# A change to a kernel

A Trainium2 kernel in Tile for eight cores. Each change is traced through the code before it is run; then its result is given, and at the end why.

## The inputs

From the reference program:

~~~python
D_MODEL = 1024
BATCH = 1
SEQ = 512
DEPTH = 2
GRID_W = 64
CTX_LEN = 256
N_MIXERS = 2
N_HEADS = 16
N_KV_HEADS = 4
HEAD_DIM = 64
GROUP = N_HEADS // N_KV_HEADS
Q_WIDTH = N_HEADS * HEAD_DIM
KV_WIDTH = N_KV_HEADS * HEAD_DIM
WINDOW = 128
BLOCK = 128
SPAN = BLOCK + 2 * WINDOW
ROPE_BASE = 10000.0
AXIS_DIM = HEAD_DIM // 2
FOURIER_GROUPS = 4
FOURIER_GROUP_CH = D_MODEL // FOURIER_GROUPS
D_FF = 2816
N_MOD = 9
LN_EPS = 1e-5
ALPHA = (2.0 * DEPTH) ** 0.25
BETA = (8.0 * DEPTH) ** -0.25
NEG_INF = -1e30
N_ATTN_LAYERS = (DEPTH + N_MIXERS - 1) // N_MIXERS
N_FOURIER_LAYERS = (DEPTH + N_MIXERS - 2) // N_MIXERS
kernel_name = "hybrid_window_sink_gqa_fnet_macaron_deepnorm"
_drawn_inputs = setup_float32
def setup_float32(seed: int = 0) -> dict:
    key = jax.random.key(0)
    ks = jax.random.split(key, 16)
    def nrm(k, shape, s):
        return jax.random.normal(k, shape, jnp.float32) * s
    qkv_w = Q_WIDTH + 2 * KV_WIDTH
    return {
        "x": nrm(ks[0], (BATCH, SEQ, D_MODEL), 1.0),
        "c": nrm(ks[1], (BATCH, D_MODEL), 1.0),
        "ctx": nrm(ks[2], (BATCH, CTX_LEN, D_MODEL), 1.0),
        "c_ctx": nrm(ks[3], (D_MODEL,), 1.0),
        "mod_w": nrm(ks[4], (DEPTH, D_MODEL, N_MOD * D_MODEL), D_MODEL ** -0.5),
        "mod_b": nrm(ks[5], (DEPTH, N_MOD * D_MODEL), 0.02),
        "ln_g": 1.0 + nrm(ks[6], (DEPTH, 3, D_MODEL), 0.02),
        "ln_b": nrm(ks[7], (DEPTH, 3, D_MODEL), 0.02),
        "ffn_wi": nrm(ks[8], (DEPTH, 2, D_MODEL, 2 * D_FF), D_MODEL ** -0.5),
        "ffn_wo": nrm(ks[9], (DEPTH, 2, D_FF, D_MODEL), BETA * D_FF ** -0.5),
        "attn_wqkv": nrm(ks[10], (N_ATTN_LAYERS, D_MODEL, qkv_w), D_MODEL ** -0.5),
        "attn_bqkv": nrm(ks[11], (N_ATTN_LAYERS, qkv_w), 0.02),
        "attn_wo": nrm(ks[12], (N_ATTN_LAYERS, Q_WIDTH, D_MODEL), BETA * Q_WIDTH ** -0.5),
        "attn_sink": nrm(ks[13], (N_ATTN_LAYERS, N_HEADS), 1.0),
        "fourier_wo": nrm(ks[14], (N_FOURIER_LAYERS, D_MODEL, D_MODEL), BETA * D_MODEL ** -0.5),
    }
def setup_float32(seed=0):
    import zlib
    import numpy as np
    out = dict(_drawn_inputs(seed))
    spreads = {}
    factors = {'mod_b': 4.112, 'attn_bqkv': 8.0, 'attn_sink': 8.0}
    for name, (base, spread) in spreads.items():
        noise = np.random.default_rng([zlib.crc32(name.encode()), seed]).standard_normal(out[name].shape)
        drawn = base * np.exp(spread * noise) if base else spread * noise
        out[name] = __import__('jax').numpy.asarray(drawn.astype(out[name].dtype))
    for name, factor in factors.items():
        out[name] = (out[name] * factor).astype(out[name].dtype)
    return out
def setup_inputs():
    return {k: jnp.asarray(v).astype(jnp.bfloat16) for k, v in setup_float32(0).items()}
~~~

## The kernel

This version passes the check below. Parts that the changes do not touch are left out, as marked.

~~~python
import math
import ml_dtypes
import numpy as np
import concourse.bass as bass
import concourse.tile as tile
from concourse import mybir
BF = mybir.dt.bfloat16
F32 = mybir.dt.float32
I32 = mybir.dt.int32
ACT = mybir.ActivationFunctionType
ALU = mybir.AluOpType
AX = mybir.AxisListType
ENG = mybir.EngineType
GROUPS = [list(range(8))]
CORES = ("core_a", "core_b", "hbm")
ALPHA = 4.0 ** 0.25
EPS = 1e-5
NEG = -1e30
FJ = [(0, 128), (128, 128), (256, 96)]
def input_shard_spec():
    return {
        "c": (None, CORES),
# ... lines 23 to 28 stand in the diff
    ident = np.eye(128, dtype=np.float32)
    row, col = np.arange(128)[:, None], np.arange(128)[None, :]
    upper = np.where(col > row, NEG, 0.0)
    lower = np.where(col < row, NEG, 0.0)
    sels = []
    for h in range(2):
        sel = np.zeros((128, 128), np.float32)
# ... lines 36 to 41 left out
        sels.append(sel)
    small = np.concatenate([ident, upper, lower] + sels, axis=1).astype(bf)
    pos = np.arange(512)
    inv = 10000.0 ** (-np.arange(0, 32, 2) / 32.0)
    d = np.arange(64)
    ang = np.where((d < 32)[:, None], (pos // 64)[None, :], (pos % 64)[None, :]) * inv[d % 16][:, None]
# ... lines 48 to 60 stand in the diff
    csl = csl.reshape(2, 4, 128, 512).transpose(2, 0, 1, 3).reshape(128, 4096).astype(bf)
    return small, rope, csg, csl
def kernel(tc, ins, outs):
    nc = tc.nc
    out = outs[0]
    small_np, rope_np, csg_np, csl_np = _tables()
    small_d = nc.inline_tensor(small_np, name="tab_small")
    rope_d = nc.inline_tensor(rope_np, name="tab_rope")
    csg_d = nc.inline_tensor(csg_np, name="tab_csg")
    csl_d = nc.inline_tensor(csl_np, name="tab_csl")
    pending = []
    def pump(inst, n=1):
        for _ in range(n):
            if not pending:
                return
            for d in pending.pop(0)():
                tc.add_manual_dep(
                    d.ins, inst.ins.name,
                    mybir.DependencyInfo(mybir.DependencyClass.Sync, mybir.DependencyReason.DATA),
                    reason="spread the loads",
                )
    with (
        tc.sbuf_pool(name="const", bufs=1) as cp,
        tc.sbuf_pool(name="wts", bufs=2) as wp,
        tc.sbuf_pool(name="work", bufs=2) as wk,
        tc.psum_pool(name="psum", bufs=1) as pp,
    ):
        def mm_bank(shape, dt=F32):
            return pp.tile(shape, dt, name="mm", tag="mm", bufs=7)
# ... lines 90 to 96 stand in the diff
        whole = [(0, 2), (2, 2)]
        rs_buf = {k: [cp.tile([128, 1024], BF, name=f"rs_{k[0]}_{i}")[:] for i in range(2)] for k in whole + [(4, 2)]}
        ag_buf = {k: [cp.tile([128, 1024], BF, name=f"ag_{k[0]}_{i}")[:] for i in range(2)] for k in whole + [(4, 2)]}
        for d in (rs_buf, ag_buf):
# ... lines 101 to 112 stand in the diff
        ):
            sems = list(col.sems)
            def exchange(dst, src, **kw):
                sem = sems.pop(0)
                inc = col.remote_dma_broadcast_einops(dst, src, remote_sem=sem, **kw)
                col.wait_inc(sem, inc, acquire=[dst])
            cc = cp.tile([128, 2], BF, name="cc")
            nc.sync.dma_start(out=modw[:, 0:2048], in_=ins["mod_w"][0, :, 0:2048])
            nc.scalar.dma_start(out=cc[:, 0:1], in_=ins["c"][0, :].unsqueeze(1))
            nc.scalar.dma_start(out=cc[:, 1:2], in_=ins["c_ctx"][:].unsqueeze(1))
# ... lines 123 to 131 left out
            nc.sync.dma_start(out=x_raw[:, 4, :], in_=ins["ctx"][0, 0:128])
            nc.sync.dma_start(out=x_raw[:, 5, :], in_=ins["ctx"][0, 128:256])
            nc.sync.dma_start(out=vec_raw[0:72, 0, :], in_=ins["mod_b"][0, :].rearrange("(k p) -> k p", p=128))
            pid = nc.sync.partition_id()
            pidg = nc.gpsimd.partition_id()
            wi_t, wo_t = {}, {}
            def load_ffn(k, l, i):
                si = ins["ffn_wi"][l, i].rearrange("(c p) f -> p c f", p=128)
                so = ins["ffn_wo"][l, i]
                def wi(t, off, c0, c1):
                    if k not in wi_t:
                        wi_t[k] = (wp.tile([128, 8, 352], BF, name="wa"), wp.tile([128, 8, 352], BF, name="wg"))
                    return [nc.sync.dma_start(out=wi_t[k][t][:, c0:c1, :],
                                              in_=si[:, c0:c1, bass.ds(pid * 352 + off, 352)])]
# ... lines 146 to 155 left out
            ls_i, ls_o = load_ffn(0, 0, 0)
            def load_mod(l, c0, c1):
                return [nc.sync.dma_start(out=modw[:, c0:c1], in_=ins["mod_w"][l, :, c0:c1])]
            wqkv = cp.tile([128, 8, 256], BF, name="wqkv")
            wsrc = ins["attn_wqkv"][0].rearrange("(c p) f -> p c f", p=128)
# ... lines 161 to 167 stand in the diff
                if not csl_box:
                    csl_box.append(cp.tile([128, 2, 4, 512], BF, name="csl", tag="x_raw"))
                return [nc.sync.dma_start(out=csl_box[0][:, i].rearrange("p b l -> p (b l)"),
                                          in_=csl_d[:, i * 2048:(i + 1) * 2048])]
            def load_attn_small():
                return [
                    nc.sync.dma_start(out=small[:, 128:640], in_=small_d[:, 128:640]),
                    nc.sync.dma_start(out=bqkv[:, 0:1], in_=ab[bass.ds(pid * 128, 128)].unsqueeze(1)),
                    nc.sync.dma_start(out=bqkv[0:64, 1:2], in_=ab[bass.ds((pid // 2) * 64 + 1024, 64)].unsqueeze(1)),
                    nc.sync.dma_start(out=bqkv[64:128, 1:2], in_=ab[bass.ds((pid // 2) * 64 + 1280, 64)].unsqueeze(1)),
                    nc.sync.dma_start(out=sink_b[:], in_=ins["attn_sink"][0:1, bass.ds(pid * 2, 2)].to_broadcast([128, 2])),
                    nc.sync.dma_start(out=rope[:], in_=rope_d[:, :]),
                ]
            def load_kv():
                return [
                    nc.sync.dma_start(out=wqkv[:, :, 128:192], in_=wsrc[:, :, bass.ds((pid // 2) * 64 + 1024, 64)]),
                    nc.sync.dma_start(out=wqkv[:, :, 192:256], in_=wsrc[:, :, bass.ds((pid // 2) * 64 + 1280, 64)]),
                ]
            def load_q():
# ... lines 187 to 193 stand in the diff
                                                       in_=src[r * 128:r * 128 + 256, :].rearrange("(r p) f -> p r f", p=128))]
                        for r in (0, 2, 4, 6)]
            ones = cp.tile([128, 128], BF, name="ones")
            nc.vector.memset(ones[:], 1.0 / 1024.0)
            pidv = nc.vector.partition_id()
            def warm(k):
                ps = mm_bank([128, 128])
                for _ in range(k):
                    nc.tensor.matmul(ps[:], ones[:], ones[:], start=True, stop=True)
            warm(30)
            sc = cp.tile([128, 2], BF, name="sc")
            nc.scalar.activation(sc[:], cc[:], ACT.Silu)
            vecs = cp.tile([128, 3, 96], F32, name="vecs")
            def vec_T(i, rows):
                ps = mm_bank([128, 128], BF)
                nc.tensor.transpose(ps[:, 0:rows], vec_raw[0:rows, i, :], ident[0:rows, 0:rows])
                (nc.scalar.copy if i == 1 else nc.vector.tensor_copy)(vecs[:, i, 0:rows], ps[:, 0:rows])
            modv = [cp.tile([128, 72, 2], F32, name="modv0"), cp.tile([128, 72, 1], F32, name="modv1")]
            def mods_mm(l, ps, off, k0, k1, nv):
                for k in range(k0, k1):
                    nc.tensor.matmul(ps[:, (k - off) * nv:(k - off + 1) * nv], modw[:, k * 128:(k + 1) * 128],
                                     sc[:, 0:nv], start=True, stop=True)
            def mods_send(l, k0, k1, rx, nv, ps=None):
                nk = k1 - k0
                if ps is None:
                    ps = mm_bank([128, nk * nv])
                    mods_mm(l, ps, k0, k0, k1, nv)
                tx = cp.tile([128, nk * nv], F32, name=f"mod_tx{l}_{k0}")
                cpy = (nc.scalar.copy if l else nc.vector.tensor_copy)(tx[:], ps[:])
                exchange(rx[:], tx[:], repeat="R p f -> S p R f")
                return cpy
            def mods_recv(l, k0, k1, rx, nv):
                nk = k1 - k0
                dst = modv[l][:, k0:k1, :]
                red = wk.tile([128, nk * nv], F32, name="mod_red")
                nc.vector.tensor_reduce(red[:], rx[:].rearrange("p r f -> p f r"), axis=AX.X, op=ALU.add)
                nc.vector.tensor_tensor(dst, red[:].rearrange("p (k v) -> p k v", v=nv),
                                        vecs[:, l, k0:k1].unsqueeze(2).to_broadcast([128, nk, nv]), op=ALU.add)
            def modvec(l, j, v=0):
                return modv[l][:, j * 8:(j + 1) * 8, v]
# ... lines 234 to 237 left out
            def prep_x(b0, first=None):
                for b in (b0, b0 + 1):
                    ps = mm_bank([128, 8, 128], BF)
# ... lines 241 to 246 left out
                    else:
                        nc.scalar.copy(xT[:, :, b, :], ps[:])
                for b in (b0, b0 + 1):
                    eng, p = (nc.vector, pidv) if first else (nc.gpsimd, pidg)
# ... lines 251 to 268 left out
            def ffn_down(n, gate, rs_dst, wo, hid, hooks, dve):
# ... lines 270 to 277 left out
                for half in range(2):
                    src = wk.tile([128, 8, 4, n], BF, name="rs_src", tag=f"rs_src{n}", bufs=3)
# ... lines 280 to 286 left out
            def ffn(wid, rhs, n, gate, rs_dst, hooks={}, loads=0, dve=(3, 7)):
                T = 8 * n
                wa, wg = wi_t[wid]
                wo = wo_t[wid]
                hid = wk.tile([128, 3, T], BF, name="hid", tag=f"hid{n}")
                run(hooks, "s")
                for j, (f0, m) in enumerate(FJ):
                    pg = mm_bank([128, T])
                    for c in range(8):
                        nc.tensor.matmul(pg[0:m, :], wg[:, c, f0:f0 + m], rhs(c), start=c == 0, stop=c == 7)
                    run(hooks, f"m{j}")
                    sg = wk.tile([128, T], BF, name="sg", tag=f"sg{n}")
                    nc.scalar.activation(sg[0:m, :], pg[0:m, :], ACT.Silu)
                    run(hooks, f"g{j}")
                    pa = mm_bank([128, T])
                    for c in range(8):
                        nc.tensor.matmul(pa[0:m, :], wa[:, c, f0:f0 + m], rhs(c), start=c == 0, stop=c == 7)
                    run(hooks, f"a{j}")
                    op = nc.vector.tensor_tensor(hid[0:m, j, :], pa[0:m, :], sg[0:m, :], op=ALU.mult)
                    if j == 0:
                        pump(op, loads)
                    run(hooks, f"h{j}")
                ffn_down(n, gate, rs_dst, wo, hid, hooks, dve)
            def sum_up(rx, n, xa, loads=0, pe=False):
                W = 4 * n
                def gather(i, z):
                    r = rx[i]
                    if pe and i == 1:
                        ps = mm_bank([128, 4, n])
                        for k in range(8):
                            nc.tensor.matmul(ps[:].rearrange("p c t -> p (c t)"), ident, r[:, k, :], start=k == 0, stop=k == 7)
                        op = nc.vector.tensor_tensor(z, ps[:], xa[:, 4:8], op=ALU.add)
                        pump(op, loads)
                        return
                    s1 = wk.tile([128, 4, W], BF, name="s1", tag=f"s1{n}")
                    op = nc.vector.tensor_tensor(s1[:], r[:, 0:4, :], r[:, 4:8, :], op=ALU.add)
                    if i == 1:
                        pump(op, loads)
                    s2 = wk.tile([128, 2, W], BF, name="s2", tag=f"s2{n}")
                    nc.vector.tensor_tensor(s2[:], s1[:, 0:2, :], s1[:, 2:4, :], op=ALU.add)
                    s3 = wk.tile([128, W], BF, name="s3", tag=f"s3{n}")
                    nc.vector.tensor_tensor(s3[:], s2[:, 0, :], s2[:, 1, :], op=ALU.add)
                    nc.vector.tensor_tensor(z, s3[:].rearrange("p (c t) -> p c t", c=4), xa[:, i * 4:i * 4 + 4], op=ALU.add)
                return gather
            def project(wo, rx, n, xa, gate, loads=0):
                def gather(i, z):
                    ps = mm_bank([128, 4, n])
                    for c in range(4):
                        o = (i * 4 + c) * 128
                        for r in range(8):
                            nc.tensor.matmul(ps[:, c, :], wo[:, r, o:o + 128], rx[:, r, :], start=r == 0, stop=r == 7)
                    t = wk.tile([128, 4, n], F32, name="gy", tag=f"gy{n}")
                    cs = slice(i * 4, i * 4 + 4)
                    op = nc.vector.tensor_tensor(t[:], ps[:], gate[:, cs].unsqueeze(2).to_broadcast([128, 4, n]), op=ALU.mult)
                    if i == 1:
# ... lines 342 to 347 stand in the diff
                zc = wk.tile([128, 8, n], F32, name="zc", tag=f"zc{n}")
                zg = wk.tile([128, 8, n], BF, name="zg", tag=f"zg{n}")
                box = {}
                H = [slice(0, 4), slice(4, 8)]
                def row(v, k=4):
                    return v[:].unsqueeze(1).to_broadcast([128, k, n])
                def col(v, cs=slice(0, 8)):
                    return v[:, cs].unsqueeze(2).to_broadcast([128, cs.stop - cs.start, n])
                def gather(i):
                    fetch(i, z[:, H[i]])
                    nc.scalar.activation(zz[:, H[i], 1, :], z[:, H[i]], ACT.Square)
# ... lines 359 to 363 left out
                def rdev():
                    G = prm[0]
                    mu, e2 = box["ps"][:, 0, :], box["ps"][:, 1, :]
                    v, t, y, m = (wk.tile([128, n], F32, name=f"ln_{k}", tag=f"ln_{k}{n}") for k in "vtym")
                    box["y"] = y
                    box["yb"] = wk.tile([128, n], BF, name="ln_yb", tag=f"ln_yb{n}")
                    nc.vector.tensor_copy(m[:], mu)
                    nc.vector.tensor_tensor(t[:], mu, m[:], op=ALU.mult)
                    nc.vector.tensor_tensor(zc[:, H[0]], z[:, H[0]], row(m), op=ALU.subtract)
                    nc.vector.scalar_tensor_tensor(v[:], e2, EPS, t[:], op0=ALU.add, op1=ALU.subtract)
                    nc.vector.tensor_tensor(zc[:, H[1]], z[:, H[1]], row(m), op=ALU.subtract)
                    nc.vector.tensor_scalar(v[:], v[:], EPS, None, op0=ALU.max)
                    nc.vector.tensor_tensor(zg[:, H[0]], zc[:, H[0]], col(G, H[0]), op=ALU.mult)
                    nc.vector.tensor_scalar(y[:].bitcast(I32), v[:].bitcast(I32), -0.5, 1597463007.0, op0=ALU.mult, op1=ALU.add)
                    nc.vector.tensor_tensor(zg[:, H[1]], zc[:, H[1]], col(G, H[1]), op=ALU.mult)
                    box["v"], box["t"] = v, t
                def refine():
                    v, t, y = box["v"], box["t"], box["y"]
                    nc.vector.tensor_tensor(t[:], y[:], y[:], op=ALU.mult)
                    nc.vector.tensor_tensor(t[:], t[:], v[:], op=ALU.mult)
                    nc.vector.scalar_tensor_tensor(t[:], t[:], -10.0 / 3.0, t[:], op0=ALU.add, op1=ALU.mult)
                    nc.vector.scalar_tensor_tensor(box["yb"][:], t[:], 5.0, y[:], op0=ALU.add, op1=ALU.mult)
                def apply():
                    t, y, B = box["t"], box["y"], prm[1]
                    for cs in H:
                        nc.vector.tensor_tensor(zg[:, cs], zg[:, cs], row(box["yb"]), op=ALU.mult)
                    for i, cs in enumerate(H):
                        h_out(i, zg[:, cs], B[:, cs])
                    if keep:
                        nc.vector.scalar_tensor_tensor(y[:], t[:], 5.0, y[:], op0=ALU.add, op1=ALU.mult)
                def update():
                    if keep:
                        nc.gpsimd.tensor_tensor(zc[:], zc[:], col(prm[2]), op=ALU.mult)
                        nc.gpsimd.tensor_tensor(zc[:], zc[:], row(box["y"], 8), op=ALU.mult)
                        nc.gpsimd.tensor_tensor(xa, zc[:], col(prm[3]), op=ALU.add)
                return lambda: gather(0), lambda: gather(1), stats, rdev, refine, apply, update
            def ln_ag(b0, nb, prm, fetch=None, loads=0, pe=False):
                n = nb * 16
                xa = xa_of(b0, nb)
                def h_out(i, hb, B):
                    h = wk.tile([128, 4, n], BF, name="h", tag=f"h{n}", bufs=4)
                    nc.vector.tensor_tensor(h[:], hb, B, op=ALU.add)
                    exchange(ag_buf[b0, nb][i], h[:].rearrange("p c t -> p (c t)"), repeat="R p f -> S p R f")
                return layer_norm(fetch or sum_up(rs_buf[b0, nb], n, xa, loads, pe), n, xa, prm, h_out)
            def ln_own(b0, nb, prm, wo, gate, loads=0):
                return ln_ag(b0, nb, prm, project(wo, ox_buf[b0, nb], nb * 16, xa_of(b0, nb), gate, loads))
            def hooked(steps, at=("s", "g0", "a1", "h1", "h1", "h2", "end"), extra={}):
                hooks = {k: list(v) for k, v in extra.items()}
                for p, f in zip(at, steps):
                    hooks.setdefault(p, []).append(f)
                return hooks
# ... lines 415 to 417 left out
            def ln_params(l, i, ml, mj, v, nm):
# ... lines 419 to 421 left out
                t = wk.tile([128, 8], F32, name="lnp_t")
                nc.vector.tensor_scalar(t[:], modvec(ml, 3 * mj + 1, v), 1.0, None, op0=ALU.add)
                nc.vector.tensor_tensor(p[:, 1], t[:], b, op=ALU.mult)
                nc.vector.scalar_tensor_tensor(p[:, 0], t[:], 0.375, g, op0=ALU.mult, op1=ALU.mult)
                nc.vector.tensor_tensor(p[:, 1], p[:, 1], modvec(ml, 3 * mj, v), op=ALU.add)
                nc.vector.tensor_copy(pb[:], p[:, 1].unsqueeze(2).to_broadcast([128, 8, 32]))
                nc.vector.tensor_scalar(p[:, 2], g, 0.375 * ALPHA, None, op0=ALU.mult)
                nc.vector.tensor_scalar(p[:, 3], b, ALPHA, None, op0=ALU.mult)
                return p[:, 0], pb[:], p[:, 2], p[:, 3]
            def half_gate(l, j, nm):
                t = cp.tile([128, 8], F32, name=f"gate_{nm}")
                nc.vector.tensor_scalar(t[:], modvec(l, 3 * j + 2), 0.5, None, op0=ALU.mult)
                return t[:]
            def xa_of(b0, nb):
                return XA[:, :, b0:b0 + nb, :].rearrange("p c b t -> p c (b t)")
            def ag_rhs(b0, nb, sub=None):
                t = [v.rearrange("p r (c b t) -> p c r b t", c=4, b=nb) for v in ag_buf[b0, nb]]
                if sub is None:
                    return lambda c: t[c // 4][:, c % 4]
                return lambda c: t[c // 4][:, c % 4, :, sub, :]
# ... lines 442 to 444 left out
            warm(8)
            vec_T(0, 72)
            prep_x(4, lambda: mods_recv(0, 0, 16, mod_rx[0], 2))
            def load_x(b):
                return [nc.sync.dma_start(out=x_raw[:, b:b + 2, :],
                                          in_=ins["x"][0, b * 128:b * 128 + 256, :].rearrange("(b p) d -> p b d", p=128))]
            def load_ln():
                return [nc.sync.dma_start(out=vec_raw[0:48, 2, :], in_=ins["ln_g"].rearrange("l i (k p) -> (l i k) p", p=128)),
                        nc.sync.dma_start(out=vec_raw[48:96, 2, :], in_=ins["ln_b"].rearrange("l i (k p) -> (l i k) p", p=128))]
            pending += [ls_i[1], lambda: load_mod(0, 2048, 3072), ls_i[2], ls_i[3], lambda: load_x(0)] + ls_o
            pump(cpy, len(pending))
            nc.vector.tensor_scalar(sc1[:], modv[0][:, 8:16, :], 1.0, None, op0=ALU.add)
            mod_x(4, 2, 1, "VAVGVAVV")
            warm(10)
            def load_vec1():
                return [nc.sync.dma_start(out=vec_raw[0:72, 1, :], in_=ins["mod_b"][1, :].rearrange("(k p) -> k p", p=128))]
            pending += [lambda i=i: load_mod(0, i * 1536, (i + 1) * 1536) for i in range(2, 6)]
# ... lines 462 to 471 stand in the diff
                v = xT[:, :, b0:b0 + nb, :].rearrange("p c b (r t) -> p c r b t", r=8)
                return lambda c: v[:, c]
            def gate_recv():
                mods_recv(0, 16, 24, mod_rx[1], 2)
                nc.vector.tensor_scalar(g_half[:], modv[0][:, 16:24, :], 0.5, None, op0=ALU.mult)
            prm = {}
            def params0():
                mods_recv(0, 24, 72, mod_rx[2], 2)
                prm["c_"] = ln_params(0, 0, 0, 1, 1, "c")
            def gate_send():
                pump(mods_send(0, 16, 24, mod_rx[1], 2), 6)
            ffn(0, rhs0(4, 2), 32, g_half[:, :, 1], rs_buf[4, 2], {
# ... lines 484 to 490 left out
            def layer_norm_late():
                prm["c"] = [None] * 4
                return ln_ag(4, 2, prm["c"], loads=6)
            def c_params():
                params0()
                prm["c"][:] = prm["c_"]
            def more_params():
                prm["f1"][:] = ln_params(0, 0, 0, 1, 0, "f1")
            def params_at():
                prm["at"] = ln_params(0, 1, 0, 2, 0, "at")
                prm["gate2"] = half_gate(0, 2, "f2")
            prm["f1"] = [None] * 4
            ffn(0, rhs0(0, 2), 32, g_half[:, :, 0], rs_buf[0, 2], {
# ... lines 504 to 507 left out
            ffn_b = (0, rhs0(2, 2), 32, g_half[:, :, 0], rs_buf[2, 2],
                     hooked(ln_ag(0, 2, prm["f1"], loads=5), extra={"h0": [params_at]}))
            bq = cp.tile([128, 2], F32, name="bq")
            nc.vector.tensor_scalar(bq[:, 0:1], bqkv[:, 0:1], 0.125, None, op0=ALU.mult)
# ... lines 512 to 523 left out
            nc.vector.tensor_scalar(slots[:, :, :, 2:4], sink_b[:].unsqueeze(1).unsqueeze(3).to_broadcast([128, 4, 2, 2]), -1.0, None, op0=ALU.mult)
            oT = {k: cp.tile([128, 8, k[1], 16], BF, name=f"oT_{k[0]}") for k in whole}
            evs = {}
            def qkv_mm(b0, nb, parts=(1, 0)):
                T = nb * 128
                rhs = ag_rhs(b0, nb)
                for which in (parts if b0 < 4 else (1,)):
                    ps = mm_bank([128, T])
                    for c in range(8):
                        nc.tensor.matmul(ps[:], wqkv[:, c, which * 128:(which + 1) * 128], rhs(c), start=c == 0, stop=c == 7)
                    ev = wk.tile([128, nb, 8, 16], BF, name=f"qkv_ev{which}", tag=f"qkv_ev{which}{nb}")
                    src = ps[:].rearrange("p (r b t) -> p b r t", r=8, b=nb)
                    lo = 0
                    if b0 >= 4:
                        lo = 64
                        nc.scalar.activation(kT[0:64, b0:b0 + nb, :].rearrange("p b (r t) -> p b r t", r=8), src[0:64], ACT.Identity,
                                             bias=bq[0:64, 1:2])
                    nc.scalar.activation(ev[lo:128], src[lo:128], ACT.Identity,
                                         bias=bq[lo:128, which:which + 1], scale=0.125 if which == 0 else 1.0)
                    evs[b0, which] = ev
            def values(b0, nb):
                ev = evs[b0, 1]
                pv = mm_bank([128, nb, 64], BF)
                for b in range(nb):
                    nc.tensor.transpose(pv[:, b, :], ev[64:128, b].rearrange("p r t -> p (r t)"), ident[64:128, 64:128])
                nc.scalar.copy(vt[:, b0:b0 + nb, 0:64], pv[:])
            def by_angle(b0, nb, which):
# ... lines 551 to 554 left out
                for i in range(2):
                    t = wk.tile([128, T], BF, name=f"rt{i}", tag=f"rt{i}{nb}")
                    nc.vector.tensor_tensor(t[0:m], ev, rope[0:m, i * 512 + b0 * 128:i * 512 + b0 * 128 + T], op=ALU.mult)
                    xs.append(t)
                evs[b0, which, 1] = xs
            def turned(b0, nb, h):
                m = 64 if h is None else 128
                xs = evs[b0, 1 if h is None else 0, 1]
                pr = mm_bank([64, nb * 128])
# ... lines 564 to 566 left out
                nc.scalar.copy(dst, pr[:].rearrange("p (b t) -> p b t", b=nb))
            def keys_of(b):
                return [4, 5] + [k for k in (b - 1, b, b + 1) if 0 <= k < 4]
            def ctx_max(b):
                pc = mm_bank([128, 2, 256])
                for h in range(2):
                    nc.tensor.matmul(pc[:, h, :], qT[:, b, h, :], kT[:, 4:6, :], start=True, stop=True)
                nc.vector.tensor_reduce(slots[:, b, :, 0], pc[:], axis=AX.X, op=ALU.max, negate=True)
            def win_max(b, win, slot):
                per = 1 if len(win) == 3 else 2
                for h0 in range(0, 2, per):
                    pw = mm_bank([128, per, len(win) * 128])
                    for h in range(h0, h0 + per):
                        for wi, kb in enumerate(win):
                            o = pw[:, h - h0, wi * 128:wi * 128 + 128]
                            if kb != b:
                                nc.tensor.matmul(o, ident, m_lo if kb < b else m_up, start=True, stop=False)
                            nc.tensor.matmul(o, qT[:, b, h, :], kT[:, kb, :], start=kb == b, stop=True)
                    nc.vector.tensor_reduce(slots[:, b, h0:h0 + per, slot], pw[:], axis=AX.X, op=ALU.max, negate=True)
# ... lines 586 to 592 stand in the diff
                row_max(b)
            probs = {}
            def neg_row(b):
                pm = mm_bank([65, 2, 128])
                for h in range(2):
                    nc.tensor.matmul(pm[:, h, :], negms[b][:, h, :], ident, start=True, stop=True)
                (nc.vector.tensor_copy if b == 1 else nc.scalar.copy)(qT[64:65, b], pm[64:65])
            def exp_scores(b):
                keys = keys_of(b)
                negm = negms[b]
                es = wk.tile([128, 2], F32, name="es")
                nc.vector.tensor_tensor(es[:], negm[:, :, 64], sink_b[:], op=ALU.add)
                qa = qT[:, b]
                PT = wk.tile([128, 5, 2, 128], BF, name="PT")
                for i0 in range(0, len(keys), 2):
                    grp = keys[i0:i0 + 2]
                    ps = mm_bank([128, 2, 256])
# ... lines 610 to 620 left out
            def weigh(b):
                PT, es = probs.pop(b)
                keys = keys_of(b)
                po = mm_bank([128, 2, 65])
# ... lines 625 to 627 left out
                den = wk.tile([128, 2], F32, name="den")
                nc.vector.tensor_tensor(den[:], es[:], po[:, :, 64], op=ALU.add)
                nc.vector.reciprocal(den[:], den[:])
                on = wk.tile([128, 2, 64], BF, name="on")
                nc.vector.tensor_tensor(on[:], po[:, :, 0:64], den[:].unsqueeze(2).to_broadcast([128, 2, 64]), op=ALU.mult)
                probs[b] = on
            def turn(b):
                on = probs.pop(b)
                pt = mm_bank([128, 128], BF)
                nc.tensor.transpose(pt[:], on[:].rearrange("p h d -> p (h d)"), ident)
                k = whole[b // 2]
# ... lines 639 to 644 stand in the diff
            ln3 = ln_ag(2, 2, prm["f1"], loads=2, pe=True)
            nc.scalar.preload_act_table(ACT.Exp)
            qkv_mm(0, 2)
            ln3[0]()
            ln3[1]()
            values(0, 2)
# ... lines 651 to 663 left out
            warm(16)
# ... lines 665 to 675 left out
            mod_ps = mm_bank([128, 72])
            mods_mm(1, mod_ps, 0, 0, 30, 1)
            values(2, 2)
# ... lines 679 to 684 left out
            turn(1)
            mods_send(1, 0, 72, mod_rx[3], 1, mod_ps)
            ln3[6]()
            scores_max(3)
            neg_row(2)
# ... lines 690 to 700 stand in the diff
            lna[5]()
            weigh(2)
            weigh(3)
# ... lines 704 to 709 stand in the diff
                prm["f2"][:] = ln_params(0, 2, 1, 0, 0, "f2")
                prm["gate1"] = half_gate(1, 0, "g1")
            def params2():
                prm["g1"][:] = ln_params(1, 0, 1, 1, 0, "g1")
            prm["f2"], prm["g1"] = [None] * 4, [None] * 4
            ffn(1, ag_rhs(0, 2), 32, prm["gate2"], rs_buf[0, 2],
                hooked(lnb, ("g0", "g0", "a0", "h0", "h0", "a1", "end"), {"d2": [params1]}), loads=3, dve=())
# ... lines 717 to 749 stand in the diff
                    f_ps[b0] = mm_bank([128, 256])
                for b in blocks:
                    for t in range(2):
                        nc.tensor.matmul(f_ps[b0][:], AB[:, b, t * 128:(t + 1) * 128], csl[:, t, b, b0 * 128:b0 * 128 + 256],
# ... lines 754 to 775 stand in the diff
            blb = cp.tile([128, 8, 32], BF, name="blb")
            nc.vector.tensor_copy(blb[:], lnrow("b", 1, 2).unsqueeze(2).to_broadcast([128, 8, 32]))
            gl, bl = gl[:], blb[:]
            dft_ch(2, 2)
            dft_seq(0, (2, 3))
# ... lines 781 to 788 stand in the diff
            lnb[1]()
            warm(46)
            lna[6]()
            def ln_out(b0, nb, pe=False):
                n = nb * 16
                xa = xa_of(b0, nb)
                h = wk.tile([128, 8, n], BF, name="ho", tag=f"ho{n}", bufs=1 + (n == 16))
                def h_out(i, hb, B):
                    nc.vector.tensor_tensor(h[:, i * 4:i * 4 + 4], hb, B, op=ALU.add)
                o = wk.tile([n, 1024], BF, name="o_row", tag=f"o_row{n}", bufs=2)
                def rows(i):
                    ps = mm_bank([n, 4, 128], BF)
                    for c in range(4):
                        nc.tensor.transpose(ps[:, c, :], h[:, i * 4 + c, :], ident)
                    (nc.scalar.copy if i else nc.vector.tensor_copy)(o[:, i * 512:i * 512 + 512], ps[:].rearrange("p c d -> p (c d)"))
                def send(i):
                    cs = slice(i * 512, i * 512 + 512)
                    exchange(fin[b0, i], o[:, cs], repeat="R p f -> S p R f")
                    for b in range(nb):
                        nc.sync.dma_start(
                            out=out[0, (b0 + b) * 128:(b0 + b + 1) * 128, cs].rearrange("(r t) d -> t r d", r=8),
                            in_=fin[b0, i][b * 16:(b + 1) * 16])
                return (*layer_norm(sum_up(rs_buf[b0, nb], n, xa, 0, pe), n, xa, (gl, bl, None, None), h_out, keep=False)[:6], rows, send)
            ffn(3, ag_rhs(0, 2), 32, gate2, rs_buf[0, 2], hooked(lnb[2:], ("m0", "g0", "h0", "h0", "end")))
            *steps, rows, send = ln_out(0, 2)
            ffn(3, ag_rhs(2, 2), 32, gate2, rs_buf[2, 2], hooked(steps, ("s", "h0", "a2", "h2", "d0", "d1"), {
# ... lines 815 to 821 left out
            assert not pending, len(pending)
            assert not sems, len(sems)
~~~

## The check

Each version is built for the chip and then run in the instruction-level simulator with its race detector on. The run must end, and the outputs must be finite and agree with the reference within bounds. A version can fail by a data race, a semaphore race, a deadlock, NaN or inf, wrong values, a read of memory that it has not written, or a refusal by the build. The simulator fills memory that was never written with NaN and refuses most reads of bytes that still belong to an earlier tile. Tile gives a tile its slot at its first write; tiles of one tag take their slots in the order in which the code first writes them, while other ready work may be reordered; a deadlock over slots is found when the kernel is built.

## Change 1, to the kernel above

~~~diff
--- before.py
+++ after.py
@@ -23,6 +23,7 @@
         "c_ctx": (CORES,),
         "mod_w": (None, CORES, None),
         "ffn_wo": (None, None, CORES, None),
+        "fourier_wo": (None, None, CORES),
     }
 def _tables():
     bf = ml_dtypes.bfloat16
@@ -48,13 +49,8 @@
     rope = np.concatenate([np.tile(np.cos(ang), (2, 1)), np.tile(np.sin(ang), (2, 1))], axis=1).astype(bf)
     m = np.arange(256)
     a256 = 2 * np.pi * np.outer(m, m) / 256.0
-    csg = np.zeros((8, 128, 2, 256), np.float32)
-    for r in range(8):
-        o = (r % 2) * 128
-        for c in range(2):
-            csg[r, :, c, :128] = np.cos(a256)[c * 128:(c + 1) * 128, o:o + 128] / 16.0
-            csg[r, :, c, 128:] = np.sin(a256)[c * 128:(c + 1) * 128, o:o + 128] / 16.0
-    csg = csg.reshape(1024, 512).astype(bf)
+    csg = np.concatenate([np.cos(a256), np.sin(a256)], axis=1) / 16.0
+    csg = csg.reshape(2, 128, 512).transpose(1, 0, 2).reshape(128, 1024).astype(bf)
     l = np.arange(512)
     a512 = 2 * np.pi * (np.outer(l, l) % 512) / 512.0
     csl = np.stack([np.cos(a512), -np.sin(a512)], 0) / math.sqrt(512.0)
@@ -90,7 +86,6 @@
         def misc_bank(shape, dt=F32):
             return pp.tile(shape, dt, name="misc", tag="misc", bufs=1)
         modw = cp.tile([128, 9216], BF, name="modw")
-        fwo = modw[:, 0:8192].rearrange("p (r f) -> p r f", r=8)
         awo = cp.tile([128, 8, 1024], BF, name="awo")
         fin = {(b, i): awo[b * 16:b * 16 + 32, :, i * 512:i * 512 + 512] for b in (0, 2) for i in range(2)}
         mod_rx = [cp.tile([128, 8, w], F32, name=f"mod_rx{i}") for i, w in enumerate((32, 16, 96, 72))]
@@ -101,12 +96,11 @@
             for k in whole + [(4, 2)]:
                 d[k] = [t.rearrange("p (r f) -> p r f", r=8) for t in d[k]]
         ox_buf = {k: cp.tile([128, 8, k[1] * 16], BF, name=f"ox_{k[0]}")[:] for k in whole}
-        fr_buf = {k: cp.tile([128, 8, k[1] * 32], BF, name=f"fr_{k[0]}")[:] for k in whole}
         shared = list(fin.values()) + [t[:] for t in mod_rx]
         for d in (rs_buf, ag_buf):
             shared += [t for v in d.values() for t in v]
-        shared += list(ox_buf.values()) + list(fr_buf.values())
-        n_ex = 50
+        shared += list(ox_buf.values())
+        n_ex = 52
         with (
             tc.manual_schedule(),
             tc.collective(replica_groups=GROUPS, shared_outs=shared, sems=n_ex) as col,
@@ -161,7 +155,9 @@
             bqkv = cp.tile([128, 2], BF, name="bqkv")
             sink_b = cp.tile([128, 2], BF, name="sink_b")
             rope = cp.tile([128, 1024], BF, name="rope")
-            csg = cp.tile([128, 2, 256], BF, name="csg")
+            csg = cp.tile([128, 2, 512], BF, name="csg")
+            fwo = cp.tile([128, 4, 2, 128], BF, name="fwo")
+            mix = cp.tile([128, 4, 2, 2, 128], BF, name="mix")
             ab = ins["attn_bqkv"][0]
             csl_box = []
             def load_csl(i):
@@ -187,7 +183,9 @@
                 return [nc.sync.dma_start(out=wqkv[:, :, 0:128], in_=wsrc[:, :, bass.ds(pid * 128, 128)])]
             def load_fourier():
                 return [
-                    nc.sync.dma_start(out=csg[:].rearrange("p c m -> p (c m)"), in_=csg_d[bass.ds(pid * 128, 128), :]),
+                    nc.sync.dma_start(out=csg[:].rearrange("p c m -> p (c m)"), in_=csg_d[:, :]),
+                    nc.sync.dma_start(out=fwo[:].rearrange("p g k f -> p (g k) f"),
+                                      in_=ins["fourier_wo"][0].rearrange("(r p) f -> p r f", p=128)),
                 ]
             def load_full(dst, src):
                 return [lambda r=r: [nc.sync.dma_start(out=dst[:, r:r + 2, :],
@@ -342,6 +340,13 @@
                         pump(op, loads)
                     nc.vector.tensor_tensor(z, t[:], xa[:, cs], op=ALU.add)
                 return gather
+            def add_up(rx, n, xa, loads=0):
+                def gather(i, z):
+                    cs = slice(i * 4, i * 4 + 4)
+                    op = nc.vector.tensor_tensor(z, rx[:, cs, :], xa[:, cs], op=ALU.add)
+                    if i == 1:
+                        pump(op, loads)
+                return gather
             def layer_norm(fetch, n, xa, prm, h_out, keep=True):
                 zz = wk.tile([128, 8, 2, n], BF, name="zz", tag=f"zz{n}")
                 z = zz[:, :, 0, :]
@@ -462,10 +467,11 @@
             pending += [load_ln, lambda: load_x(2), load_kv, load_attn_small, load_q, load_vec1]
             pending += [lambda i=i: load_mod(1, i * 1536, (i + 1) * 1536) for i in range(6)]
             pending += load_full(awo, ins["attn_wo"][0])
+            pending += [load_fourier]
             for k, l, i in ((1, 0, 1), (2, 1, 0)):
                 for ls in load_ffn(k, l, i):
                     pending += ls
-            pending += [load_fourier, lambda: load_csl(0), lambda: load_csl(1)] + load_full(fwo, ins["fourier_wo"][0])
+            pending += [lambda: load_csl(0), lambda: load_csl(1)]
             for ls in load_ffn(3, 1, 1):
                 pending += ls
             def rhs0(b0, nb):
@@ -586,7 +592,7 @@
             def row_max(b):
                 op = nc.vector.tensor_reduce(negms[b][:, :, 64], slots[:, b], axis=AX.X, op=ALU.min)
                 if b == 0:
-                    pump(op, 5)
+                    pump(op, 6)
             def scores_max(b):
                 ctx_max(b)
                 win_max(b, keys_of(b)[2:], 1)
@@ -639,6 +645,12 @@
                 (nc.scalar.copy if b == 1 else nc.vector.tensor_copy)(oT[k][:, :, b % 2, :], pt[:].rearrange("p (r t) -> p r t", r=8))
                 if b % 2:
                     exchange(ox_buf[k], oT[k][:].rearrange("p r b t -> p r (b t)"), rearrange="R p S f -> S p R f")
+            def mix_part(cc, t):
+                ps = mm_bank([128, 4, 128])
+                for k in range(2):
+                    nc.tensor.matmul(ps[:], csg[:, k, t * 256 + cc * 128:t * 256 + cc * 128 + 128], fwo[:, :, k, :],
+                                     start=k == 0, stop=k == 1)
+                nc.scalar.copy(mix[:, :, cc, t, :], ps[:])
             ffn_b[5].setdefault("a1", []).append(lambda: qkv_mm(4, 2))
             ffn_b[5].setdefault("a2", []).append(lambda: values(4, 2))
             ffn(*ffn_b)
@@ -690,11 +702,13 @@
             gate_a = modvec(0, 5)
             lna = ln_own(0, 2, prm["at"], awo, gate_a, loads=3)
             lnb = ln_own(2, 2, prm["at"], awo, gate_a)
+            mix_part(0, 0)
             lna[0]()
             lna[1]()
             exp_scores(2)
             lna[2]()
             neg_row(3)
+            mix_part(0, 1)
             exp_scores(3)
             lna[3]()
             lna[4]()
@@ -704,6 +718,8 @@
             turn(2)
             turn(3)
             nc.scalar.preload_act_table(ACT.Silu)
+            mix_part(1, 0)
+            mix_part(1, 1)
             lna[6]()
             def params1():
                 mods_recv(1, 0, 72, mod_rx[3], 1)
@@ -717,33 +733,17 @@
             ffn(1, ag_rhs(2, 2), 32, prm["gate2"], rs_buf[2, 2],
                 hooked(ln_ag(0, 2, prm["f2"], loads=4, pe=True), ("s", "a0", "a1", "h1", "h1", "h2", "end"), {"d1": [params2]}))
             gate1 = prm["gate1"]
-            def ln_fr(b0, nb, loads, pe=False):
-                n = nb * 16
-                xa = xa_of(b0, nb)
-                h = wk.tile([128, 4, 2, 2 * n], BF, name="hf", tag=f"hf{n}")
-                def h_out(i, hb, B):
-                    hs = h[:, 2 * i:2 * i + 2]
-                    nc.vector.tensor_tensor(hs[:, :, 0, :].rearrange("p g (c t) -> p g c t", c=2),
-                                            hb.rearrange("p (g c) t -> p g c t", g=2),
-                                            B.rearrange("p (g c) t -> p g c t", g=2), op=ALU.add)
-                    nc.scalar.copy(hs[:, :, 1, :], hs[:, :, 0, :])
-                    if i == 1:
-                        exchange(fr_buf[b0, nb], h[:].rearrange("p g d f -> p (g d) f"), rearrange="R p S f -> S p R f")
-                return layer_norm(sum_up(rs_buf[b0, nb], n, xa, loads, pe), n, xa, prm["g1"], h_out)
             ffn(2, ag_rhs(0, 2), 32, gate1, rs_buf[0, 2], hooked(ln_ag(2, 2, prm["f2"], loads=4)))
-            ffn(2, ag_rhs(2, 2), 32, gate1, rs_buf[2, 2], hooked(ln_fr(0, 2, 3)))
+            ffn(2, ag_rhs(2, 2), 32, gate1, rs_buf[2, 2], hooked(ln_ag(0, 2, prm["g1"], loads=3)))
             csl = csl_box[0]
             AB = cp.tile([128, 4, 256], BF, name="AB")
             def dft_ch(b0, nb):
-                fr = fr_buf[b0, nb].rearrange("p r (c b t) -> p c b r t", c=2, b=nb)
-                hc = wk.tile([128, 2, nb, 128], BF, name="hc", tag=f"hc{nb}", bufs=1)
-                (nc.vector.tensor_copy if b0 == 2 else nc.scalar.copy)(hc[:, 0].rearrange("p b (r t) -> p b r t", r=8), fr[:, 0])
-                nc.scalar.copy(hc[:, 1].rearrange("p b (r t) -> p b r t", r=8), fr[:, 1])
                 for b in range(nb):
+                    h = ag_rhs(b0, nb, b)
                     ps = mm_bank([128, 256])
-                    for c in range(2):
-                        nc.tensor.matmul(ps[:], hc[:, c, b, :], csg[:, c, :], start=c == 0, stop=c == 1)
-                    (nc.vector.tensor_copy if b == 3 else nc.scalar.copy)(AB[:, b0 + b, :], ps[:])
+                    for c in range(8):
+                        nc.tensor.matmul(ps[:], h(c), mix[:, c // 2, c % 2].rearrange("p t f -> p (t f)"), start=c == 0, stop=c == 7)
+                    (nc.vector.tensor_copy if b0 + b == 3 else nc.scalar.copy)(AB[:, b0 + b, :], ps[:])
             f_ps = {}
             def dft_seq(b0, blocks):
                 if b0 not in f_ps:
@@ -754,22 +754,27 @@
                                          start=b == 0 and t == 0, stop=b == 3 and t == 1)
             fT = {k: cp.tile([128, 8, k[1], 16], BF, name=f"fT_{k[0]}") for k in whole}
             def f_send(k):
-                (nc.scalar.copy if k[0] else nc.vector.tensor_copy)(fT[k][:], f_ps[k[0]][:].rearrange("p (b r t) -> p r b t", b=2, r=8))
+                src = f_ps[k[0]][:].rearrange("p (b r t) -> p r b t", b=2, r=8)
+                if k[0]:
+                    nc.scalar.activation(fT[k][:], src, ACT.Identity, scale=gate_own[:])
+                else:
+                    nc.vector.tensor_scalar(fT[k][:], src, gate_own[:], None, op0=ALU.mult)
                 exchange(ox_buf[k], fT[k][:].rearrange("p r b t -> p r (b t)"), rearrange="R p S f -> S p R f")
-            lnf = ln_fr(2, 2, 3, True)
+            lnf = ln_ag(2, 2, prm["g1"], loads=3, pe=True)
             dft_ch(0, 2)
             lnf[0]()
             lnf[1]()
             dft_seq(0, (0, 1))
             dft_seq(2, (0, 1))
             lnf[2]()
-            warm(68)
+            warm(40)
             lnf[3]()
             lnf[4]()
             lnf[5]()
             lnf[6]()
             prm["fo"] = ln_params(1, 1, 1, 2, 0, "fo")
-            gate = modvec(1, 5)
+            gate_own = cp.tile([128, 1], F32, name="gate_own")
+            nc.vector.tensor_copy(gate_own[:], modvec(1, 5)[:, bass.ds(pidv, 1)])
             gate2 = half_gate(1, 2, "g2")
             gl = cp.tile([128, 8], F32, name="gl")
             nc.vector.tensor_scalar(gl[:], lnrow("g", 1, 2), 0.375, None, op0=ALU.mult)
@@ -781,8 +786,8 @@
             f_send((0, 2))
             dft_seq(2, (2, 3))
             f_send((2, 2))
-            lna = ln_own(0, 2, prm["fo"], fwo, gate, loads=3)
-            lnb = ln_own(2, 2, prm["fo"], fwo, gate, loads=1)
+            lna = ln_ag(0, 2, prm["fo"], add_up(ox_buf[0, 2], 32, xa_of(0, 2), 3))
+            lnb = ln_ag(2, 2, prm["fo"], add_up(ox_buf[2, 2], 32, xa_of(2, 2), 1))
             for f in lna[:6]:
                 f()
             lnb[0]()
~~~

### Trace

1. The diff, in order.
 - Shard spec: `fourier_wo` is split over cores on its last dimension, so `ins["fourier_wo"][0]` becomes [1024, 128].
 - `csg` table: one [128, 1024] table for all cores replaces the per-core rows.
 - `fwo` stops being a view of `modw`. `fr_buf` goes, and `n_ex` goes from 50 to 52.
 - New tiles: `csg` [128,2,512], `fwo` [128,4,2,128], `mix` [128,4,2,2,128].
 - `load_fourier` now makes two DMAs, sits after `awo` in `pending`, and `load_full(fwo, ...)` goes.
 - `add_up` is new. `row_max` pumps 6.
 - `mix_part` is called four times (tag `mm`, ACT copies).
 - `ln_fr` is replaced by `ln_ag`, and `dft_ch` reads `ag_rhs` and `mix`.
 - `f_send` multiplies by `gate_own`; `lna`/`lnb` use `add_up(ox_buf...)`.

2. Exchange count. Each `ln_fr` made one exchange (`if i == 1`), twice in all: 2. Each `ln_ag` exchanges in `h_out(0)` and `h_out(1)`, twice in all: 4. The two layer norms with `prm["fo"]` were `ln_own`, which is `ln_ag`, so they stay at 2 each. 50 + 2 = 52, so `assert not sems` holds and each exchange keeps its own semaphore.

3. Does `load_fourier` come out of `pending` before `mix_part(0, 0)`? From the printed list: 4 `load_mod(0)`, 6 small loads, 6 `load_mod(1)`, 4 `awo`, so 20, and `load_fourier` is item 21. Printed pumps before it is used: 6 in `gate_send`, 6 in `layer_norm_late`, 5 in `ffn_b`, 2 in `ln3`, 6 in `row_max(0)`, a sum of 25. Pumps on omitted lines could only add. `row_max(0)` lies before `scores_max(3)`, hence before the calls. Both `csg` and `fwo` are written first.

4. Do the weight loads of the later FFNs slip? If `load_ffn` gives 7 closures (four `ls_i` are indexed; three `ls_o` is an assumption that fits `FJ`), the old total is 20+14+3+4+7 = 48. The printed pumps give 24 up to `row_max(0)` and 3+3+4+4+3+3+3+1 = 24 after, which matches. The new total is 44 against 49 pumps, and `pump` returns on an empty list.
 - After `row_max(0)`: 25. `lna[1]`: 28, which ends set 1 (items 22-28) before `ffn(1)`.
 - `ffn(1)` trips: 31, then 35, ending set 2 before `ffn(2)`.
 - `ffn(2, ag_rhs(0,2))`: 39, meaning both `csl` halves and two loads of set 3.
 - Then 42, and 44 in `lnf[1]`, before `ffn(3)`.

5. Set 3 is loaded earlier than before. With `wp` at two buffers it takes set 1's `wa`/`wg` slots. Is its first write traced before set 1's last reader? The last reader is in `ffn(1, ag_rhs(2, 2), ...)`, which is fully emitted before item 38 is popped inside `ffn(2)`. The release therefore has all its readers behind it, and no slot cycle forms.

6. `mix_part` operands. `csg[p,k,j]` holds row k*128+p. The stationary slice for `cc`, `t` is 128 columns, giving M = channel inside half `cc`. The DFT matrix is symmetric, so the contraction over row m is right. The moving operand `fwo[:, :, k, :]` is [128,4,128], 512 columns; the output is 512 fp32 = 2 KiB, one bank, the limit the Trainium skill gives. The group runs `start=k == 0`, `stop=k == 1`, alone in its bank. ACT reads PSUM and writes `mix[:, :, cc, t, :]`. First trip (0,0) and last (1,1) cover all four (cc,t) quarters, and the last is emitted before `dft_ch(0, 2)`.

7. Bank pressure from `mix_part`: each bank is filled by two matmuls whose inputs come from loads already issued, then freed by an ACT copy. PE waits on that DMA, and the DMA waits on the earlier `row_max(0)` op. Nothing later is needed to free the bank, so the seven-slot rotation advances.

8. `dft_ch` by hand for b0=0, b=1, c=5: `t[1][:, 1, :, 1, :]` is [128, 8, 16], steps 128 and 1, in (r, t) order, i.e. natural token order within the block, matching `csl`. It pairs with `mix[:, 2, 1]`, group 2 half 1, which is channels 640-767, chunk 5. The merge of t and f is contiguous, 256 columns. Is a stationary operand with two free dimensions legal? Partitions come from dim 0 and later dims are element steps, as the Trainium skill states for TensorE's stationary operand too; 128 columns result. Trips c=0 and c=7 carry `start` and `stop`.

9. Values. AB = H·(C·W) and H·(S·W) for the core's own 128 output columns; `csl` supplies cos and -sin. The projection is linear, so moving it before the sequence DFT preserves the result. Core R's output is channel chunk R, delivered into `ox_buf[:, R, :]`, and `add_up` adds chunk c to `xa[:, c]`: [128,4,32] on both sides. The gate for chunk R is column R of `modvec(1,5)`, taken by `bass.ds(pidv, 1)` on the vector engine. That shard order follows pid is supported by `ffn_wo`'s shard pairing with `pid * 352`.

10. `gate_own` timing: it reads `modv[1]`, written by `mods_recv(1, 0, 72, ...)` in `params1` long before, and is written ahead of `f_send((0, 2))`. It is fp32 [128,1], usable as an ACT scale pointer and as a VectorE scalar pointer. PSUM is the single tensor input in each, and the output goes to SBUF.

11. Can a remote broadcast overwrite `ag_buf` while another core reads it? For `ag_buf[0,2]` with `g1`: a sender needs `rs_buf[0,2]` from all cores, and each core's contribution follows its `ffn(2, ag_rhs(0,2))` reads through `hid`. For the `fo` write: the sender needs `ox_buf` from all cores, and each `fT` depends on `f_ps`, which needs all four AB blocks, hence every `dft_ch` read. The same chain covers `ag_buf[2,2]`. Both halves are sent only after `stats`, which needs both inputs, so the overwrite is ordered.

12. `ox_buf`: the attention contents are read by `project`. `f_send` on any core follows that core's `ffn` chain, fed by broadcasts that all cores made after their projections. `XA`: `lnf[6]` updates before `lnb[0]` reads, a tracked local dependency. `modw` loses an alias, which removes hazards only.

13. Space: `fwo` +2 KiB, `mix` +4, `csg` +1; `fr_buf` -2, `hf` -2, `hc` -1. Growth is about 2 KiB; the total cannot be formed from the printed lines. The `h32` tag has four buffers and its users appear in program order, two at a time.

14. Weighing: no fault stands. The riskiest new access is the remote write into `ag_buf[0,2]`, reused for the Fourier input and then for `fo`. It is closed by `sum_up(rs_buf[b0, nb], ...)` in the first case and by `f_ps` needing every block, through `stop=b == 3 and t == 1`, in the second. The remaining doubt is the strided stationary operand and the space total. The forecast is a pass.

Verdict before the run: it passes the check (chance of passing: 85 in 100).

### Result

The version was refused by the build.

~~~text
AssertionError: matmul: the stationary operand (lhsT) lowers to [[1024, 128], [128, 8], [1, 16]], which must be a [K, M] pattern with exactly one free dimension (got 3 dims including the partition dim); slice or rearrange lhsT so its free dims merge (the compiler back end: "RHS AP can only have one free dimension")
~~~

## Trying a fix

The build names the stationary operand: partitions [1024, 128], then free dims [128, 8] and [1, 16]; only one free dimension is allowed. `dft_ch` passes `h(c)` there. `ag_rhs(b0, nb, b)` picks one block of a `(c b t)` row of 4*2*16 = 128 elements, so t runs 16 elements at step 1 and r jumps 128, not 16. The two cannot merge. Step 8 derived this shape and wrongly called it legal; the change set it off by replacing the packed `hc` with `h(c)`. Swapping the operands would put output channels on partitions, while `dft_seq` needs tokens there. A repair must pack each chunk's 128 tokens first. `modw`, idle once layer 1's modulation is computed, holds 4*1024 packed elements without a new tile. The other new stationary operand, the `csg` slice, is already contiguous.

~~~diff
--- before.py
+++ after.py
@@ -740,8 +740,12 @@
             def dft_ch(b0, nb):
                 for b in range(nb):
-                    h = ag_rhs(b0, nb, b)
+                    hc = modw[:, (b0 + b) * 1024:(b0 + b + 1) * 1024].rearrange("p (c l) -> p c l", c=8)
+                    for i, v in enumerate(ag_buf[b0, nb]):
+                        hv = v.rearrange("p r (c b t) -> p c r b t", c=4, b=nb)[:, :, :, b, :]
+                        (nc.vector.tensor_copy if i else nc.scalar.copy)(
+                            hc[:, i * 4:i * 4 + 4].rearrange("p c (r t) -> p c r t", r=8), hv)
                     ps = mm_bank([128, 256])
                     for c in range(8):
-                        nc.tensor.matmul(ps[:], h(c), mix[:, c // 2, c % 2].rearrange("p t f -> p (t f)"), start=c == 0, stop=c == 7)
+                        nc.tensor.matmul(ps[:], hc[:, c, :], mix[:, c // 2, c % 2].rearrange("p t f -> p (t f)"), start=c == 0, stop=c == 7)
                     (nc.vector.tensor_copy if b0 + b == 3 else nc.scalar.copy)(AB[:, b0 + b, :], ps[:])
             f_ps = {}
~~~

Each `hc[:, c, :]` is 128 contiguous elements, so the operand has one free dimension, in the same (r, t) token order. The copies have three free dimensions, as the old `hc` copies had. No tile is added. The remote overwrite of `ag_buf` still follows the copies through `AB`, `f_ps` and `fT`. What remains is a second refusal hidden by the first, such as the space total of the change or the register-indexed `gate_own` copy; that risk is moderate. Chance of passing: 83 in 100.

The patched version passed the check.

The run confirms that `dft_ch` builds with packed chunks, and that exchanges, loads, space and values hold; no chip ran it. The patch cures the fault. It gives up feeding `ag_buf` straight to the matmul: there are eight staging copies, two per block, where the kernel before the change had four into `hc`; the matmuls depend on them, and `modw` carries data again. The try said that a repair must pack each chunk's tokens first, which is too strict. With each row laid out as (t c b) by `h_out`, t would step by 8 and r by 128 = 8 × 16, so the two would merge without a copy. The other `ag_rhs` readers would need the matching view if their rows were laid out so too. The choice of engine for each copy was not tested alone.

## Why change 1 failed

The deciding rule is the build's own, for a matmul without `perf_mode=DoubleRow`: partition dimension apart, lhsT has to lower to one step and one count, so an outer step has to equal the inner step times the inner count. Before the change the copies into `hc` protected these lines, since they laid (r t) down as one run of tokens. The callers `ffn` and `qkv_mm` use the `ag_rhs` views as the moving operand.

On a chip. The build refuses this version, so no program exists and nothing reaches a chip.

The trace in hindsight. Step 8 went wrong at its question "Is a stationary operand with two free dimensions legal?". The statement of the Trainium skill that it leaned on tells how later dims are addressed; it does not follow from it that lhsT may have two free dimensions. Step 8 made a merge test for the moving operand ("The merge of t and f is contiguous") and not for the stationary one.

Printed hints were there: the deleted `hc` copies regrouped (r t) before the matmul, and printed stationary operands such as `csg[:, k, ...]` and `wo[:, r, o:o + 128]` are single slices. Step 14 still named "the strided stationary operand" as a doubt, yet forecast a pass.

The other doubt, the space total, came to nothing: the patched version adds no tile and fits. Its run also bears out the 52 exchanges and the emptied `pending` list. The orderings of steps 11 and 12 hold there too, with the copies as the readers of `ag_buf` in `dft_ch`.

To carry over. When a change removes a staging copy and feeds a strided view straight to a matmul as lhsT, write out the view's [step, count] pairs and check that its free dimensions merge into one (outer step = inner step × inner count). A several-dimension view that serves as the moving operand does not show that it may be stationary.
